# A change to a kernel

A Trainium2 kernel in Tile. Each change is traced through the code before it is run; then its result is given, and at the end why.

## The inputs

From the reference program:

~~~python
D_MODEL = 1024
BATCH = 1
SEQ = 256
DEPTH = 2
HEAD_DIM = 64
MIX_HEADS = 12
MIX_WIDTH = MIX_HEADS * HEAD_DIM
MEM_HEADS = 4
MEM_WIDTH = MEM_HEADS * HEAD_DIM
MEM_LEN = 256
CONV_WIDTH = 3
ROPE_DIM = HEAD_DIM // 4
ROPE_THETA = 500000.0
MOBA_BLOCK = 256
MOBA_TOPK = 3
MOBA_Q_CHUNK = 16
D_FF = 2816
N_EXPERTS = 8
TOP_K = 2
LN_EPS = 1e-5
N_A_LAYERS = DEPTH // 2
N_B_LAYERS = DEPTH - N_A_LAYERS
N_DENSE = (DEPTH + 1) // 2
N_MOE = DEPTH // 2
DEEPNORM_ALPHA = float((2 * DEPTH) ** 0.25)
DEEPNORM_BETA = float((8 * DEPTH) ** -0.25)
ATTN_SCALE = HEAD_DIM ** -0.5
kernel_name = 'hybrid_shortconv_moba_yoco_deepnorm_moe'
_drawn_inputs = setup_inputs
def setup_inputs(seed: int = 0) -> dict:
    key = jax.random.key(seed)
    ks = jax.random.split(key, 20)
    f32 = jnp.float32
    def nrm(k, shape, scale):
        return jax.random.normal(k, shape, f32) * scale
    x = nrm(ks[0], (BATCH, SEQ, D_MODEL), 1.0)
    mem = nrm(ks[1], (BATCH, MEM_LEN, D_MODEL), 1.0)
    offset = jax.random.randint(ks[2], (BATCH, 1), 0, 1024, dtype=jnp.int32)
    positions = offset + jnp.arange(SEQ, dtype=jnp.int32)[None, :]
    w_in_a = nrm(ks[3], (N_A_LAYERS, D_MODEL, 3 * MIX_WIDTH + MEM_WIDTH), D_MODEL ** -0.5)
    conv_a = nrm(ks[4], (N_A_LAYERS, CONV_WIDTH, MIX_WIDTH), CONV_WIDTH ** -0.5)
    w_q_b = nrm(ks[5], (N_B_LAYERS, D_MODEL, MIX_WIDTH + MEM_WIDTH), D_MODEL ** -0.5)
    w_kv_shared = nrm(ks[6], (D_MODEL, 2 * MIX_WIDTH), D_MODEL ** -0.5)
    w_mem_kv = nrm(ks[7], (DEPTH, D_MODEL, 2 * MEM_WIDTH), D_MODEL ** -0.5)
    w_o = nrm(ks[8], (DEPTH, MIX_WIDTH + MEM_WIDTH, D_MODEL), (MIX_WIDTH + MEM_WIDTH) ** -0.5 * DEEPNORM_BETA)
    ln1_g = 1.0 + nrm(ks[9], (DEPTH, D_MODEL), 0.02)
    ln1_b = nrm(ks[10], (DEPTH, D_MODEL), 0.02)
    ln2_g = 1.0 + nrm(ks[11], (DEPTH, D_MODEL), 0.02)
    ln2_b = nrm(ks[12], (DEPTH, D_MODEL), 0.02)
    w_gu_dense = nrm(ks[13], (N_DENSE, D_MODEL, 2 * D_FF), D_MODEL ** -0.5)
    w_down_dense = nrm(ks[14], (N_DENSE, D_FF, D_MODEL), D_FF ** -0.5 * DEEPNORM_BETA)
    w_router = nrm(ks[15], (N_MOE, D_MODEL, N_EXPERTS), D_MODEL ** -0.5)
    w_gu_moe = nrm(ks[16], (N_MOE, N_EXPERTS, D_MODEL, 2 * D_FF), D_MODEL ** -0.5)
    w_down_moe = nrm(ks[17], (N_MOE, N_EXPERTS, D_FF, D_MODEL), D_FF ** -0.5 * DEEPNORM_BETA)
    return {'x': x, 'mem': mem, 'positions': positions, 'w_in_a': w_in_a, 'conv_a': conv_a,
            'w_q_b': w_q_b, 'w_kv_shared': w_kv_shared, 'w_mem_kv': w_mem_kv, 'w_o': w_o,
            'ln1_g': ln1_g, 'ln1_b': ln1_b, 'ln2_g': ln2_g, 'ln2_b': ln2_b,
            'w_gu_dense': w_gu_dense, 'w_down_dense': w_down_dense, 'w_router': w_router,
            'w_gu_moe': w_gu_moe, 'w_down_moe': w_down_moe}
def setup_inputs(seed=0):
    import zlib
    import numpy as np
    out = dict(_drawn_inputs(seed))
    spreads = {}
    factors = {}
    for name, (base, spread) in spreads.items():
        noise = np.random.default_rng([zlib.crc32(name.encode()), seed]).standard_normal(out[name].shape)
        drawn = base * np.exp(spread * noise) if base else spread * noise
        out[name] = jnp.asarray(drawn.astype(out[name].dtype))
    for name, factor in factors.items():
        out[name] = (out[name] * factor).astype(out[name].dtype)
    return out
~~~

## The kernel

This version passes the check below. Parts that the changes do not touch are left out, as marked.

~~~python
from contextlib import ExitStack, contextmanager
import numpy as np
import concourse.bacc as _bacc
import concourse.bass as bass
import concourse.tile as tile
from concourse import mybir
from concourse._compat import with_exitstack
from concourse.bass_utils import run_bass_kernel_spmd
from concourse.masks import make_identity
F32 = mybir.dt.float32
F32R = mybir.dt.float32r
BF16 = mybir.dt.bfloat16
I32 = mybir.dt.int32
AF = mybir.ActivationFunctionType
OP = mybir.AluOpType
AX = mybir.AxisListType
P = 128
D = 1024
KT = 8
S = 256
TB = 2
HD = 64
MIX = 768
MEMW = 256
DFF = 2816
NF = DFF // P
NE = 8
HALF = 64
CAP = 96
PARTS = 3
PC = 2048
ALPHA = float(4 ** 0.25)
EPS = 1e-5
SCALE = 0.125
OFF = 1000.0
INV_FREQ = (1.0, 0.1939227432012558, 0.03760603070259094, 0.007292664609849453, 0.0014142135623842478,
            0.00027424818836152554, 5.3182957344688475e-05, 1.0313385246263351e-05)
@with_exitstack
def trunk_kernel(ctx: ExitStack, tc: tile.TileContext, x, mem, positions, w_in_a, conv_a, w_q_b,
# ... lines 40 to 42 left out
    pool = lambda n, **k: tc.tile_pool(name=n, bufs=1, **k)
    const = ctx.enter_context(pool("const"))
    ring = ctx.enter_context(pool("ring"))
    res = ctx.enter_context(pool("res"))
    small = ctx.enter_context(pool("small"))
    psum = ctx.enter_context(pool("psum", space=bass.MemoryType.PSUM))
    ctx.enter_context(tc.manual_schedule())
    def banks(n=2):
        return [psum.tile([P, 512], F32, name="pa", tag="pa", bufs=4) for _ in range(n)]
    def bank():
        return psum.tile([P, 512], F32, name="pb", tag="pb", bufs=4)
    def mm(o, l, r, start, stop=True):
        nc.tensor.matmul(o, l, r, start=start, stop=stop, skip_group_check=True)
    class Stream:
        def __init__(self):
            self.specs, self.parts, self.raw = [], {}, {}
            self.pools, self.split_pools, self.home = [], [], {}
            self.n_dma = self.n_hi = self.n_lo = self.n_got = self.n_done = 0
            self.held = False
            self.spare, self.lag = 0, 1
            self.n_split = 0
        def add(self, *specs):
            self.specs += specs
        def slots(self, pool, tag, bufs):
            self.pools.append([pool, tag, bufs, 0])
            return self.pools[-1]
        def split_slots(self, pool, tag, bufs):
            self.split_pools.append([pool, tag, bufs, 0, bufs])
            return self.split_pools[-1]
        def retire(self, p):
            p[2] = 0
        def drop(self, p):
            assert p[2] == p[3] == 0
        def load(self, limit=None):
            while self.n_dma < min(len(self.specs), limit or len(self.specs)):
                free = [p for p in self.pools if p[3] < p[2]]
                if not free:
                    return
                p = free[0]
                p[3] += 1
                src, dims = self.specs[self.n_dma]
                n = int(np.prod(dims))
                raw = p[0].tile([P, PC], F32, name="raw", tag=p[1], bufs=p[2])
                if len(dims) == 3 and dims[0] == 1:
                    nc.sync.dma_start(raw[:, :n].rearrange("p (b c) -> p b c", b=dims[1]), src[:, 0])
                elif len(dims) == 3:
                    v = raw[:, :n].rearrange("p (a b c) -> p a b c", a=dims[0], b=dims[1])
                    for s in range(dims[1]):
                        nc.sync.dma_start(v[:, :, s], src[:, :, s])
                else:
                    nc.sync.dma_start(raw[:, :n].rearrange("p (a b) -> p a b", a=dims[0]), src)
                self.raw[self.n_dma] = (raw, n, p)
                self.n_dma += 1
        def more(self):
            return self.n_hi < min(self.n_dma, self.n_split) and any(p[3] < p[2] for p in self.split_pools)
        def high(self):
            raw, n, _ = self.raw[self.n_hi]
            p = [p for p in self.split_pools if p[3] < p[2]][0]
            p[3] += 1
            self.home[self.n_hi] = p
            hi = p[0].tile([P, PC], F32R, name="hi", tag="hi" + p[1], bufs=p[2])
            nc.scalar.copy(hi[:, :n], raw[:, :n])
            self.parts[self.n_hi] = [hi[:, :n].rearrange("p (a b) -> p a b", a=self.specs[self.n_hi][1][0])]
            self.n_hi += 1
        def low(self):
            raw, n, p = self.raw.pop(self.n_lo)
            q = self.home[self.n_lo]
            lo = q[0].tile([P, PC], F32R, name="lo", tag="lo" + q[1], bufs=q[4])
            hi = self.parts[self.n_lo][0]
            v = lo[:, :n].rearrange("p (a b) -> p a b", a=hi.shape[1])
            (nc.gpsimd if self.spare > 0 else nc.vector).tensor_sub(
                v, raw[:, :n].rearrange("p (a b) -> p a b", a=hi.shape[1]), hi)
            self.spare -= 1
            self.parts[self.n_lo].append(v)
            self.n_lo += 1
            p[3] -= 1
            self.load()
        def pump(self):
            while not self.held:
                more = self.more()
                if more:
                    self.high()
                if self.n_lo < self.n_hi - (self.lag if self.n_hi < self.n_split else 0):
                    self.low()
                elif not more:
                    return
        def highs(self):
            while self.more():
                self.high()
        def step(self):
            if self.more():
                self.high()
                self.low()
        def lows(self):
            while self.n_lo < self.n_hi:
                self.low()
        def get(self, n=1):
            got = []
            for _ in range(n):
                while self.n_hi <= self.n_got:
                    self.high()
                while self.n_lo <= self.n_got:
                    self.low()
                got.append(self.parts.pop(self.n_got))
                self.n_got += 1
            return got
        def done(self):
            self.home.pop(self.n_done)[3] -= 1
            self.n_done += 1
            self.pump()
        def whole(self):
            assert self.n_got >= self.n_split and self.n_got < self.n_dma
            raw, n, _ = self.raw[self.n_got]
            self.n_got += 1
            return raw[:, :n].rearrange("p (a b) -> p a b", a=self.specs[self.n_got - 1][1][0])
        def passed(self):
            self.raw.pop(self.n_done)[2][3] -= 1
            self.n_done += 1
            self.load()
        @contextmanager
        def hold(self):
            self.held = True
            yield
            self.held = False
            self.pump()
    RAW, RAW2, MORE, SPLIT = 3, 4, 1, 3
    st = Stream()
    st.split_slots(ring, "", SPLIT)
    st.slots(ring, "raw", RAW)
    def rows(w):
        return w.rearrange("(k p) c -> p k c", p=P)
    def split(hi, lo, src):
        nc.scalar.copy(hi, src)
        nc.vector.tensor_sub(lo, src, hi)
    identf = const.tile([P, P], F32, name="identf")
    make_identity(nc, identf)
# ... lines 179 to 182 left out
    xh = act.tile([P, KT, S], F32R, name="xh", tag="xh")
    xl = act.tile([P, KT, S], F32R, name="xl", tag="xl")
    def trans_split(src, hi, lo, tb, halves=(0, 1)):
        for h in halves:
            pt = bank()
            for i in range(4):
                nc.tensor.transpose(pt[:, i * P:(i + 1) * P], src[:, (4 * h + i) * P:(4 * h + i + 1) * P],
                                    identf)
            ptv = pt.rearrange("p (a b) -> p a b", a=4)
            split(hi[:, 4 * h:4 * h + 4, tb * P:(tb + 1) * P], lo[:, 4 * h:4 * h + 4, tb * P:(tb + 1) * P], ptv)
    def last(gen, tasks=(), every=1):
        tasks, v = list(tasks), None
        for i, v in enumerate(gen):
            if i % every == every - 1 and tasks:
                t = tasks.pop(0)
                if t:
                    t()
        for t in tasks:
            if t:
                t()
        return v
# ... lines 204 to 206 left out
        for _ in range(n):
# ... lines 208 to 219 left out
    def prod_ts(dst, piece, ah, al, kt0=0, first=True, done=True, late=False, outer=False):
# ... lines 221 to 225 left out
        dst = list(enumerate(dst))
        for part in [[d] for d in dst] if outer else [dst]:
            start = first
            for i, term in enumerate(terms):
                for k, a, w in term:
                    for j, d in part:
                        mm(d, a(kt0 + k), w[:, k, j * 512:j * 512 + d.shape[-1]], start=start)
                    start = False
                if i + 1 < len(terms):
                    yield
        if done:
            st.done()
        yield
    def rsqrt(v, n):
        z = small.tile([P, n], F32, name="rs_z", tag="rs_z", bufs=2)
        i = small.tile([P, n], I32, name="rs_i", tag="rs_i", bufs=2)
        u = small.tile([P, n], F32, name="rs_u", tag="rs_u", bufs=2)
        nc.vector.tensor_scalar(i, v.bitcast(I32), 1, None, op0=OP.logical_shift_right)
        nc.vector.tensor_scalar(z.bitcast(I32), i, -1.0, float(0x5f3759df), op0=OP.mult, op1=OP.add)
        c = 1.0
        for _ in range(3):
            if n == 1:
                nc.vector.scalar_tensor_tensor(u, z, v, z, op0=OP.mult, op1=OP.mult)
            else:
                nc.vector.tensor_tensor(u, z, v, op=OP.mult)
                nc.vector.tensor_tensor(u, u, z, op=OP.mult)
            nc.vector.scalar_tensor_tensor(z, u, 3.0 / (c * c), z, op0=OP.subtract, op1=OP.mult)
            c = -0.5 * c ** 3
        nc.vector.tensor_scalar(z, z, c, None, op0=OP.mult)
        return z
    def ln_vectors(pool, g, b, tag="ln_gb", **k):
        t = pool.tile([P, 2, D], F32, name="ln_gb", tag=tag, **k)
        for i, v in enumerate((g, b)):
            nc.sync.dma_start(t[:, i], bass.AP(tensor=v.tensor, offset=v.offset, ap=[[0, P], [1, D]]))
        return t
    def ln_sums(dst, old, add):
        stats = small.tile([P, 2, 6], F32, name="ln_st", tag="ln_st", bufs=2)
        for h in range(2):
            sl = slice(h * 512, (h + 1) * 512)
            if add is not None:
                nc.vector.scalar_tensor_tensor(dst[:, sl], old[:, sl], ALPHA, add[h], op0=OP.mult, op1=OP.add)
            nc.vector.bn_stats(stats[:, h], dst[:, sl])
        return stats
    def ln_scale(mv, n):
        v = small.tile([P, n], F32, name="ln_v", tag="ln_v", bufs=2)
        nc.vector.tensor_scalar(v, mv[:, :, 1], EPS, None, op0=OP.add)
        return rsqrt(v, n)
    def ln_apply(dst, sl, mean, z, gb):
        nc.vector.scalar_tensor_tensor(dst[:, sl], dst[:, sl], mean, gb[:, 0, sl], op0=OP.subtract, op1=OP.mult)
        nc.vector.scalar_tensor_tensor(dst[:, sl], dst[:, sl], z, gb[:, 1, sl], op0=OP.mult, op1=OP.add)
    def ln_apply_gpsimd(dst, sl, mean, z, gb):
        nc.gpsimd.tensor_scalar(dst[:, sl], dst[:, sl], mean, z, op0=OP.subtract, op1=OP.mult)
        nc.gpsimd.tensor_mul(dst[:, sl], dst[:, sl], gb[:, 0, sl])
        nc.gpsimd.tensor_add(dst[:, sl], dst[:, sl], gb[:, 1, sl])
    def layer_norm(dst, old, add, gb, mid=None):
        mv = small.tile([P, 1, 2], F32, name="ln_mv", tag="ln_mv", bufs=2)
        stats = ln_sums(dst, old, add)
        if mid:
            mid()
        nc.vector.bn_aggr(mv[:, 0], stats)
        z = ln_scale(mv, 1)
        for h in range(2):
            ln_apply(dst, slice(h * 512, (h + 1) * 512), mv[:, 0, 0:1], z, gb)
    class Unit:
        def __init__(self, pool, q, k, v, causal, oh, ol):
            self.pool, self.q, self.k, self.v, self.causal, self.oh, self.ol = pool, q, k, v, causal, oh, ol
        def scores(self):
            mx = small.tile([P, 2, 2], F32, name="sm_m", tag="sm_m", bufs=2)
            sm = small.tile([P, 2, 2], F32, name="sm_s", tag="sm_s", bufs=2)
            self.p = []
            ps = []
            for qb in range(2):
                nk = P * (qb + 1) if self.causal else S
                s = bank()[:, :2 * nk].rearrange("p (h k) -> p h k", h=2)
                mm(s, self.q[:, qb * P:(qb + 1) * P], self.k[:, :, :nk], start=True)
                if self.causal:
                    mm(s[:, :, nk - P:nk], identb, maskb[:, None, :].to_broadcast([P, 2, P]), start=False)
                nc.vector.tensor_reduce(mx[:, qb], s, axis=AX.X, op=OP.max)
                ps.append((s, nk))
            nc.vector.tensor_scalar(mx, mx, -SCALE, None, op0=OP.mult)
            for qb, (s, nk) in enumerate(ps):
                p = self.pool.tile([P, 2, S], F32, name="prob", tag="prob", bufs=4)
                for h in range(2):
                    nc.scalar.activation(p[:, h, :nk], s[:, h], AF.Exp, bias=mx[:, qb, h:h + 1], scale=SCALE,
                                         accum_out=sm[:, qb, h:h + 1])
# ... lines 311 to 315 left out
        def transp(self):
            self.pt = []
            for h in range(2):
# ... lines 319 to 325 left out
                t = self.pool.tile([P, 2, S], F32, name="probT", tag="probT", bufs=4)
                tf = t.rearrange("p k q -> p (k q)")
                e = nc.scalar.copy if h == 0 else nc.vector.tensor_copy
                if self.causal:
                    e(t[:, 0], ps[:, 0:S])
                    e(t[:, 1, P:], ps[:, S + P:])
                else:
                    e(tf, ps)
                self.pt.append(t)
        def values(self):
            ps = bank()
            for kb in range(2):
                q0 = kb * P if self.causal else 0
                for h in range(2):
                    mm(ps[h * HD:(h + 1) * HD, q0:S], self.v[kb][:, h * HD:(h + 1) * HD],
                       self.pt[h][:, kb, q0:], start=(kb == 0))
            split(self.oh, self.ol, ps[:, :S])
    def cols(w, c0, n, ks=None):
        out, k = [], 0
        for q in ks or [PC // n] * (KT * n // PC):
            out.append((w[:, k:k + q, c0:c0 + n], (q, n)))
            k += q
        return out
    W_O_ORDER = ((0, 2, 6, 4), (6, 0, 2, 4))
    def wo_specs(l):
        return [(rows(w_o[l])[:, k:k + 2], (2, D)) for k in W_O_ORDER[l]]
# ... lines 352 to 354 left out
    NG = NF // 2
    TAIL = 3
# ... lines 357 to 361 left out
    def up_specs(g):
        return [(wg[:, 4 * i:4 * i + 4, :, g * 256:(g + 1) * 256], (4, 2, 256)) for i in range(2)]
    def down_spec(g):
        return (wd[:, 2 * g:2 * g + 2], (2, D))
# ... lines 366 to 373 left out
    CH = [[(0, 2), (2, 8), (10, 8), (18, 4)]] + [[(0, 8), (8, 8), (16, 6)]] * (NE - 1)
    wgu = [w_gu_moe[0, e].rearrange("(k p) (s f) -> p k s f", p=P, s=2) for e in range(NE)]
    wdn = [rows(w_down_moe[0, e]) for e in range(NE)]
    STEPS = [(e, c) for e in range(NE) for c in range(len(CH[e]))]
    def expert_up(e, c):
        f0, nf = CH[e][c]
        w, step = nf * P, PC // (2 * nf * P)
        return [(wgu[e][:, k:k + step, :, f0 * P:f0 * P + w], (step, 2, w)) for k in range(0, KT, step)]
    def expert_down(e, c):
        f0, nf = CH[e][c]
        return [(wdn[e][:, f0 + j:f0 + j + 2], (2, D)) for j in range(0, nf, 2)]
    def expert_specs():
        for i, s in enumerate(STEPS):
            st.add(*expert_up(*s))
            if i > 0:
                st.add(*expert_down(*STEPS[i - 1]))
        st.add(*expert_down(*STEPS[-1]))
    st.n_split = len(st.specs)
    expert_specs()
    more = ExitStack()
    raw1 = st.slots(more.enter_context(pool("more")), "raw1", 2)
    xt = res.tile([P, TB, D], F32, name="xt", tag="xt", bufs=2)
    for h in range(2):
        for tb in range(TB):
            nc.sync.dma_start(xt[:, tb, h * 512:(h + 1) * 512], x[0, tb * P:(tb + 1) * P, h * 512:(h + 1) * 512])
            if tb == 0:
                st.load(h + 1)
    st.load(4)
    mem_t = res.tile([P, TB, D], F32, name="xt", tag="xt", bufs=2)
    for h in range(2):
        for tb in range(TB):
            trans_split(xt[:, tb], xh, xl, tb, (h,))
            if tb == 0:
                st.high()
                st.lows()
    st.load()
    st.pump()
    mh = act.tile([P, KT, S], F32R, name="mh")
    ml = act.tile([P, KT, S], F32R, name="ml")
    qm = act.tile([P, 2, S], F32, name="qm")
    km = act.tile([P, 2, 2, S], F32, name="km")
    vm = act.tile([P, 2, MEMW], F32, name="vm")
    conv = st_mem.enter_context(pool("conv", side="right"))
    cT = conv.tile([P, 6, S], F32, name="cT")
    zT = conv.tile([P, 6, S + 2], F32, name="zT")
    yT = cT
    cw = conv.tile([P, 18], F32, name="cw")
    memT_h = conv.tile([P, KT, S], F32R, name="memT_h")
    memT_l = conv.tile([P, KT, S], F32R, name="memT_l")
    cw_in = conv.tile([18, P], F32, name="cw_in")
    nc.gpsimd.dma_start(cw_in, conv_a[0].rearrange("k (b p) -> (k b) p", p=P))
    nc.gpsimd.memset(zT[:, :, 0:2], 0.0)
    nc.gpsimd.memset(km[0:HD, :, 1, :], 0.0)
    nc.gpsimd.memset(km[HD:P, :, 0, :], 0.0)
    gb = ln_vectors(act, ln1_g[0], ln1_b[0])
    wr = const.tile([P, KT, NE], F32, name="wr")
    nc.gpsimd.dma_start(wr, rows(w_router[0]))
    iota = const.tile([P, PARTS, CAP], F32, name="iota")
    nc.gpsimd.iota(iota, pattern=[[CAP, PARTS], [1, CAP]], base=-int(OFF), channel_multiplier=0,
                   allow_small_or_imprecise_dtypes=True)
    ones = const.tile([P, P], F32, name="ones")
    nc.gpsimd.memset(ones, 1.0)
    before = const.tile([P, P], F32, name="before")
    nc.gpsimd.affine_select(before, ones, pattern=[[1, P]], compare_op=OP.is_gt, fill=0.0, base=0,
                            channel_multiplier=-1)
    lower = const.tile([P, TB, NE, NE], F32, name="lower")
    nc.gpsimd.memset(lower, 1.0)
    nc.gpsimd.affine_select(lower, lower, pattern=[[0, TB], [1, NE], [-1, NE]], compare_op=OP.is_gt, fill=0.0,
                            base=0, channel_multiplier=0)
    posi = const.tile([P, TB], I32, name="posi")
    nc.gpsimd.dma_start(posi, positions[0].rearrange("(t p) -> p t", p=P))
    def load_mem():
        for tb in range(TB):
            nc.sync.dma_start(mem_t[:, tb], mem[0, tb * P:(tb + 1) * P])
    v = last(prod_ws(5, 4, xh, xl), [None, None, load_mem])
    for h in range(2):
        nc.scalar.copy(cT[:, 2 * h:2 * h + 2], v[h])
    ptc = bank()
    nc.tensor.transpose(ptc[:, :18], cw_in, identf[:18, :18])
    nc.vector.tensor_copy(cw, ptc[:, :18])
    st.retire(raw1)
    v = last(prod_ws(2, 4, xh, xl))
    nc.scalar.copy(cT[:, 4:6], v[0])
    nc.vector.tensor_tensor(zT[:, 0:2, 2:], cT[:, 0:2], v[1], op=OP.mult)
    def conv_taps(i):
        nc.vector.tensor_scalar(yT[:, i], zT[:, i, 2:], cw[:, 12 + i:13 + i], None, op0=OP.mult)
        for k in (1, 0):
            nc.vector.scalar_tensor_tensor(yT[:, i], zT[:, i, k:k + S], cw[:, 6 * k + i:6 * k + i + 1],
                                           yT[:, i], op0=OP.mult, op1=OP.add)
# ... lines 463 to 468 left out
    v = last(prod_ws(1, 2, xh, xl), [lambda: conv_taps(0), None, lambda: conv_taps(1), None, lambda: conv_taps(2)])
    nc.scalar.copy(qm, v[0])
    def mem_keys(tasks=()):
        v = last(prod_ws(1, 2, memT_h, memT_l), tasks)
        nc.scalar.copy(km[0:HD, :, 0, :], v[0][0:HD])
        nc.scalar.copy(km[HD:P, :, 1, :], v[0][HD:P])
    def mem_values(tasks=(), tasks2=()):
        pv = bank()
        pc = st.get()[0]
        for mb in range(2):
            sl = slice(mb * P, (mb + 1) * P)
            last(prod_ts([pv[:, mb * MEMW:(mb + 1) * MEMW]], pc, lambda k: memT_h[:, k, sl],
                         lambda k: memT_l[:, k, sl], done=mb == 1), tasks2 if mb else tasks)
        nc.scalar.copy(vm.rearrange("p a b -> p (a b)"), pv)
    def mem_units(pool):
        return [Unit(pool, qm[:, i], km[:, i], [vm[:, kb, i * P:(i + 1) * P] for kb in range(2)], False,
                     mh[:, 6 + i], ml[:, 6 + i]) for i in range(2)]
# ... lines 486 to 492 left out
    def gate_out(v, i0):
        for h in range(len(v)):
            sl = slice(i0 + 2 * h, i0 + 2 * h + 2)
            nc.vector.tensor_tensor(yT[:, sl], yT[:, sl], v[h], op=OP.mult)
            split(mh[:, sl], ml[:, sl], yT[:, sl])
    v = last(prod_ws(2, 4, xh, xl), [None, None, None, units[0].transp, None, units[1].transp, units[0].values,
                                     units[1].values])
# ... lines 500 to 503 left out
    def wo_prod(l, dst, pc, i, tb, done, **kw):
        k0 = W_O_ORDER[l][i]
        sl = slice(tb * P, (tb + 1) * P)
        last(prod_ts(dst, pc, lambda k: mh[:, k0 + k, sl], lambda k: ml[:, k0 + k, sl], first=(i == 0), done=done,
                     **kw))
    x1 = res.tile([P, TB, D], F32, name="xt", tag="xt", bufs=2)
    more = ExitStack()
    raw1 = st.slots(more.enter_context(pool("more")), "raw1", 2)
    st.load()
    dst = [banks(), banks()]
    pcs = []
    for i in range(2):
        pcs += st.get()
        for tb in range(TB):
# ... lines 518 to 520 left out
        wo_prod(0, dst[0], pcs[i], i, 0, False, outer=(i == 3))
    st.lows()
    st.spare = 2
    layer_norm(x1[:, 0], xt[:, 0], dst[0], gb)
    for i in (2, 3):
        wo_prod(0, dst[1], pcs[i], i, 1, True, outer=(i == 3))
# ... lines 527 to 530 left out
        gb = ln_vectors(act, ln2_g[0], ln2_b[0])
# ... lines 532 to 537 left out
    def up(g):
        v = last(prod_ws(2, 4, xh, xl))
        sg = ffn.tile([P, 2, S], F32, name="sg", tag="sg", bufs=2)
        hh = ffn.tile([P, 2, S], F32R, name="hh", tag="hh", bufs=TAIL + 1)
        hl = ffn.tile([P, 2, S], F32R, name="hl", tag="hl", bufs=TAIL + 1)
        nc.scalar.activation(sg, v[0], AF.Silu)
        nc.vector.tensor_tensor(sg, sg, v[1], op=OP.mult)
        split(hh, hl, sg)
        hT[g] = (hh, hl)
    def down(g, pc, tb, done, **kw):
        hh, hl = hT[g]
        sl = slice(tb * P, (tb + 1) * P)
        last(prod_ts(dn[tb], pc, lambda k: hh[:, k, sl], lambda k: hl[:, k, sl], first=(g == 0), done=done,
                     **kw))
    posf = const.tile([P, TB], F32, name="posf")
    cs = const.tile([P, TB, 2, 8], F32, name="cs")
    sn = const.tile([P, TB, 2, 8], F32, name="sn")
    ang = const.tile([P, TB, 8], F32, name="ang")
    red = const.tile([P, TB, 8], F32, name="red")
# ... lines 557 to 589 left out
    x2 = res.tile([P, TB, D], F32, name="xt", tag="xt", bufs=2)
# ... lines 591 to 593 left out
    st.spare = 2
# ... lines 595 to 603 left out
    gb = ln_vectors(act, ln1_g[1], ln1_b[1])
    att = st_att.enter_context(pool("att1"))
    kb = att.tile([P, 6, 2, S], F32, name="kb")
    vb = att.tile([P, 2, MIX], F32, name="vb")
    qT = att.tile([P, 6, S], F32, name="qT")
    nc.gpsimd.memset(kb[0:HD, :, 1, :], 0.0)
    nc.gpsimd.memset(kb[HD:P, :, 0, :], 0.0)
    identb = att.tile([P, P], BF16, name="identb")
    make_identity(nc, identb)
    maskb = att.tile([P, P], BF16, name="maskb")
# ... lines 614 to 616 left out
    def token_prod(pt, pcs, tb, done=True, late=False):
        sl = slice(tb * P, (tb + 1) * P)
        for i, pc in enumerate(pcs):
            yield from prod_ts([pt[1][:, :MIX - 512] if i == 2 else pt[0]], pc, lambda k: xh[:, k, sl],
                               lambda k: xl[:, k, sl], kt0=4 * (i % 2), first=(i != 1), done=done and tb == 1,
                               late=(late and i == 0))
    def rope(pt, tb):
        t = att.tile([P, 12, HD], F32, name="roped", tag="roped", bufs=2)
        a = att.tile([P, 12, 2, 8], F32, name="rot")
# ... lines 626 to 636 left out
    def turn_heads(t, tb, i0, n, keys):
        ps = bank()
        for i in range(n):
            nc.tensor.transpose(ps[:, i * P:(i + 1) * P], t[:, (i0 + i) * P:(i0 + i + 1) * P], identf)
        v = ps[:, :n * P].rearrange("p (i t) -> p i t", i=n)
        sl = slice(tb * P, (tb + 1) * P)
        if keys:
            nc.vector.tensor_copy(kb[0:HD, i0:i0 + n, 0, sl], v[0:HD])
            nc.scalar.copy(kb[HD:P, i0:i0 + n, 1, sl], v[HD:P])
        else:
            nc.scalar.copy(qT[:, i0:i0 + n, sl], v)
    def turn_task(store, tb, i0, n, keys):
        return lambda: turn_heads(store[tb], tb, i0, n, keys)
    kt, qt = {}, {}
    pcs = st.get(3)
    for tb in range(TB):
        pt = banks()
        last(token_prod(pt, pcs, tb, late=(tb == 0)), [] if tb else [None] * 9 + [lambda: trans_split(x2[:, 1], xh, xl, 1)])
        kt[tb] = rope(pt, tb)
    v = last(prod_ws(1, 2, xh, xl), [None, turn_task(kt, 0, 0, 4, True), None, turn_task(kt, 0, 4, 2, True)])
    nc.scalar.copy(qm, v[0])
    units = mem_units(att)
    units += [Unit(att, qT[:, i], kb[:, i], [vb[:, k, i * P:(i + 1) * P] for k in range(2)], True,
# ... lines 660 to 671 left out
    def value_rows(tb, tasks):
        pt = banks()
        last(token_prod(pt, pcs, tb), tasks)
        nc.scalar.copy(vb[:, tb, :512], pt[0])
        nc.vector.tensor_copy(vb[:, tb, 512:], pt[1][:, :MIX - 512])
    u = units[2:]
    st.spare = 8
# ... lines 679 to 682 left out
    dst = [banks(), banks()]
# ... lines 684 to 704 left out
    st_att.close()
    early = ctx.enter_context(pool("early", side="right"))
    st.slots(early, "raw2", RAW2)
    st.load()
    x3 = res.tile([P, TB, D], F32, name="xt", tag="xt", bufs=2)
    wo_prod(1, dst[0], pcs[3], 3, 0, False, outer=True)
    st.spare = 8
    layer_norm(x3[:, 0], x2[:, 0], dst[0], gb)
    wo_prod(1, dst[1], pcs[2], 2, 1, True)
    wo_prod(1, dst[1], pcs[3], 3, 1, True, outer=True)
    st.lows()
    lg = small.tile([P, TB, NE], F32, name="lg")
    xf = {}
    def turn_rows(tb):
        xf[tb] = early.tile([P, KT, P], F32, name="xf", tag="y", bufs=3)
        for h in range(2):
            pt = bank()
            for i in range(4):
                nc.tensor.transpose(pt[:, i * P:(i + 1) * P], x3[:, tb, (4 * h + i) * P:(4 * h + i + 1) * P],
                                    identf)
            (nc.vector.tensor_copy if h else nc.scalar.copy)(
                xf[tb][:, 4 * h:4 * h + 4].rearrange("p a b -> p (a b)"), pt)
    def logits(tb):
        ps = bank()
        for k in range(KT):
            mm(ps[:, :NE], xf[tb][:, k], wr[:, k], start=(k == 0), stop=(k == KT - 1))
        (nc.vector.tensor_copy if tb else nc.scalar.copy)(lg[:, tb], ps[:, :NE])
    layer_norm(x3[:, 1], x2[:, 1], dst[1], gb, lambda: turn_rows(0))
    st.drop(split4)
    st1.close()
    moe = ctx.enter_context(pool("moe"))
    xth = moe.tile([P, TB, D], F32R, name="xth")
    xtl = res.tile([P, TB, D], F32R, name="xtl", tag="xt", bufs=2)
    raw3 = st.slots(moe, "raw3", 1)
    st.slots(moe, "raw5", MORE)
    st.slots(ring, "hi", SPLIT)
    st.slots(ring, "lo", SPLIT)
    st.load()
    T3 = [P, TB, NE]
    T4 = [P, TB, NE, NE]
    rt = lambda n, s=T3: moe.tile(s, F32, name=n)
    mx = rt("r_mx", [P, TB])
    pe, sel, rank, gates, slot = rt("r_p"), rt("r_sel"), rt("r_rank"), rt("r_gates"), rt("r_slot")
    g4, e4 = [moe.tile(T4, F32, name=n, tag="sT", bufs=5) for n in ("r_g4", "r_e4")]
    cnt = rt("r_cnt", [P, NE + 1])
    cnti = moe.tile([P, NE + 1], I32, name="r_cnti")
    counts = []
    def row_parts(tb):
        nc.scalar.copy(xth[:, tb], x3[:, tb])
        (nc.vector if tb else nc.gpsimd).tensor_sub(xtl[:, tb], x3[:, tb], xth[:, tb])
    def select():
        other, own = lg[:, :, None, :].to_broadcast(T4), lg[:, :, :, None].to_broadcast(T4)
        nc.vector.tensor_tensor(g4, other, own, op=OP.is_gt)
        nc.vector.tensor_tensor(e4, other, own, op=OP.is_equal)
        nc.vector.tensor_tensor(e4, e4, lower, op=OP.mult)
        nc.vector.tensor_tensor(g4, g4, e4, op=OP.add)
        nc.vector.tensor_reduce(rank, g4, axis=AX.X, op=OP.add)
        nc.vector.tensor_scalar(sel, rank, 2.0, None, op0=OP.is_lt)
    def number():
        ps = bank()
        mm(ps[:, 0:NE], before, sel[:, 0], start=True)
        mm(ps[:, NE:2 * NE], ones, sel[:, 0], start=False)
        mm(ps[:, NE:2 * NE], before, sel[:, 1], start=False)
        nc.vector.scalar_tensor_tensor(slot, sel, -OFF, ps[:, :2 * NE].rearrange("p (t e) -> p t e", t=TB),
                                       op0=OP.mult, op1=OP.add)
    pcs = [st.whole() for _ in range(2)]
    hd = {}
    def first_columns(pt, tb, k0, k1):
        for k in range(k0, k1):
            mm(pt, xf[tb][:, k], pcs[k // 4][:, k % 4], start=(k == 0))
    def first_hidden(tb, pt):
        h = moe.tile([P, 512], F32, name="h", tag="h", bufs=2)
        nc.scalar.activation(h[:, :256], pt[:, :256], AF.Silu)
        nc.vector.tensor_tensor(h[:, :256], h[:, :256], pt[:, 256:], op=OP.mult)
        hd[tb] = moe.tile([P, 2, 256], F32R, name="hd", tag="hd", bufs=2)
        split(hd[tb][:, 0], hd[tb][:, 1], h[:, :256])
    def router_gates():
        nc.vector.tensor_reduce(mx, lg, axis=AX.X, op=OP.max)
        nc.vector.tensor_tensor(pe, lg, mx[:, :, None].to_broadcast(T3), op=OP.subtract)
        nc.scalar.activation(pe, pe, AF.Exp)
        nc.vector.tensor_tensor(pe, pe, sel, op=OP.mult)
        nc.vector.tensor_reduce(mx, pe, axis=AX.X, op=OP.add)
        nc.vector.reciprocal(mx, mx)
        nc.vector.tensor_tensor(gates, pe, mx[:, :, None].to_broadcast(T3), op=OP.mult)
    def count():
        ps = bank()
        for tb in range(TB):
            mm(ps[:, :NE], ones, sel[:, tb], start=(tb == 0))
        nc.vector.tensor_copy(cnt[:, :NE], ps[:, :NE])
        nc.vector.tensor_reduce(cnt[:, NE:], ps[:, :NE], axis=AX.X, op=OP.max)
        nc.vector.tensor_copy(cnti, cnt)
    def load_counts():
        for e in range(NE + 1):
            counts.append(nc.values_load(cnti[0:1, e:e + 1], min_val=0, max_val=S))
    acc = x3
    BATCHES = ((0, 1), (2, 3, 4), (5, 6, 7))
    def experts(part):
        xg, oneh, turned, hs, hxs, hts, htxs, ys = {}, {}, {}, {}, {}, {}, {}, {}
        tasks = []
        def one_hots(es):
            so = moe.tile([P, TB, len(es), CAP], F32R, name="so", tag="so", bufs=2)
            g = moe.tile([P, KT, len(es), CAP], F32, name="xg", tag="xg", bufs=2)
            for tb in range(TB):
                for i, e in enumerate(es):
                    nc.vector.tensor_scalar(so[:, tb, i], iota[:, part], slot[:, tb, e:e + 1], None,
                                            op0=OP.is_equal)
            for i, e in enumerate(es):
                oneh[e] = so[:, :, i]
                xg[e] = g[:, :, i]
            return so, g
        def gather(so, g, k):
            ps = bank()
            n = so.shape[2] * CAP
            for j, src in enumerate((xth, xtl)):
                for tb in range(TB):
                    mm(ps[:, :n], src[:, tb, k * P:(k + 1) * P], so[:, tb].rearrange("p e s -> p (e s)"),
                       start=(j == 0 and tb == 0))
            (nc.vector.tensor_copy if k % 2 else nc.scalar.copy)(g[:, k].rearrange("p e s -> p (e s)"), ps[:, :n])
        def turn_hot(e):
            ps = bank()
            for tb in range(TB):
                nc.tensor.transpose(ps[:CAP, tb * P:(tb + 1) * P], oneh[e][:, tb].bitcast(F32), identf)
            turned[e] = moe.tile([P, TB, P], F32R, name="sT", tag="sT", bufs=5)
            nc.scalar.copy(turned[e][:CAP].rearrange("p t s -> p (t s)"), ps[:CAP, :TB * P])
        def batch_tasks(es):
            made = []
            return ([lambda: made.extend(one_hots(es))] + [lambda k=k: gather(*made, k) for k in range(KT)] +
                    [lambda e=e: turn_hot(e) for e in es])
        def some(n):
            for _ in range(min(n, len(tasks))):
                tasks.pop(0)()
        def up(e, c):
            w = CH[e][c][1] * 64
            g, (pg, pu) = xg[e], banks(2)
            pcs, k = [], 0
            while k < KT:
                pcs.append(st.whole())
                for i in range(pcs[-1].shape[1]):
                    for q in range(4):
                        o = q % 2 * 64
                        mm((pu if q > 1 else pg)[o:o + 64, :w], g[:, k, :HALF], pcs[-1][:, i, q * w:(q + 1) * w],
                           start=(k == 0))
                    k += 1
            h = moe.tile([P, 512], F32, name="h", tag="h", bufs=2)
# ... lines 849 to 852 left out
        def up_more(e, c, pcs):
            w = CH[e][c][1] * 64
            g, (px,) = xg[e], banks(1)
            k = 0
            for piece in pcs:
                for i in range(piece.shape[1]):
                    for q in range(4):
                        mm(px[32 * q:32 * q + 32, :w], g[:, k, HALF:], piece[:, i, q * w:(q + 1) * w],
                           start=(k == 0))
                    k += 1
            h = hxs[e, c]
            nc.scalar.activation(h[64:, :w], px[:64, :w], AF.Silu)
            nc.vector.tensor_tensor(h[64:, :w], h[64:, :w], px[64:, :w], op=OP.mult)
        def turn(e, c):
            n = CH[e][c][1] // 2
            h = hs.pop((e, c))
            t = hts[e, c] = moe.tile([P, 8, HALF], F32, name="hT", tag="hT", bufs=2)
            ps = bank()
            for j in range(n):
                nc.tensor.transpose(ps[:, j * P:(j + 1) * P], h[:, j * P:(j + 1) * P], identf)
            nc.scalar.copy(t[:, :2 * n].rearrange("p (b j) t -> p j b t", b=2),
                           ps[:, :n * P].rearrange("p (j b t) -> p j b t", j=n, b=2))
        def turn_more(e, c):
            n = CH[e][c][1] // 2
            h, t = hxs.pop((e, c)), htxs[e, c]
            ps = bank()
            for j in range(n):
                nc.tensor.transpose(ps[:, j * 64:(j + 1) * 64], h[64:, j * P:(j + 1) * P], identf[64:, 64:])
            nc.vector.tensor_copy(t[:, :2 * n].rearrange("p (b j) t -> p j b t", b=2),
                                  ps[:, :n * 64].rearrange("p (j b t) -> p j b t", j=n, b=2))
        def down_more(e, c, pcs):
            t, j = htxs.pop((e, c)), 0
            for piece in pcs:
                for i in range(piece.shape[1]):
                    for q in range(4):
                        mm(down.yx[32 * q:32 * q + 32, :256], t[:, j], piece[:, i, 256 * q:256 * q + 256],
                           start=(c == j == 0))
                    j += 1
            if c == len(CH[e]) - 1:
                for q in range(4):
                    nc.vector.tensor_copy(down.ya[HALF:CAP, 256 * q:256 * q + 256],
                                          down.yx[32 * q:32 * q + 32, :256])
        def down(e, c, pcs):
            t = hts.pop((e, c))
            j = 0
            for piece in pcs:
                for i in range(piece.shape[1]):
                    for q in range(2):
                        mm(down.y[64 * q:64 * q + 64], t[:, j], piece[:, i, 512 * q:512 * q + 512],
                           start=(c == j == 0))
                    j += 1
                st.passed()
        def rows_split(e):
            ya = down.ya
            yh, yl = [early.tile([P, D], F32R, name=n, tag="y", bufs=3) for n in ("yh", "yl")]
            for q in range(2):
                nc.scalar.copy(ya[:HALF, 512 * q:512 * q + 512], down.y[64 * q:64 * q + 64])
            split(yh[:CAP], yl[:CAP], ya[:CAP])
            ys[e] = yh, yl
        def scatter(e, tb, h):
            sl = slice(h * 512, (h + 1) * 512)
            ps = bank()
            for i in range(2):
                mm(ps, turned[e][:CAP, tb], ys[e][i][:CAP, sl], start=(i == 0))
            nc.vector.scalar_tensor_tensor(acc[:, tb, sl], ps, gates[:, tb, e:e + 1], acc[:, tb, sl],
                                           op0=OP.mult, op1=OP.add)
        def scatter_tasks(e):
            return [lambda tb=tb, h=h: scatter(e, tb, h) for h in range(2) for tb in range(TB)]
        def first_gather():
            ps = bank()
            for i in range(2):
                for tb in range(TB):
                    for j in range(2):
                        mm(ps[:, i * CAP:(i + 1) * CAP], hd[tb][:, j, i * P:(i + 1) * P], oneh[0][:, tb],
                           start=(i == tb == j == 0))
            hts[0, 0] = moe.tile([P, 8, HALF], F32, name="hT", tag="hT", bufs=2)
            htxs[0, 0] = moe.tile([P, 8, CAP - HALF], F32, name="hTx", tag="hTx", bufs=2)
            v = ps[:, :2 * CAP].rearrange("p (a b) -> p a b", a=2)
            nc.scalar.copy(hts[0, 0][:, :2], v[:, :, :HALF])
            nc.vector.tensor_copy(htxs[0, 0][:, :2], v[:, :, HALF:])
        def first_step(gathers):
            pt = banks(2)
            first_columns(pt[0], 0, 0, KT)
            logits(0)
            turn_rows(1)
            first_hidden(0, pt[0])
            logits(1)
            select()
            row_parts(1)
            row_parts(0)
            first_columns(pt[1], 1, 0, 6)
            number()
            count()
            first_columns(pt[1], 1, 6, KT)
            for _ in range(2):
                st.passed()
            for t in gathers[:1 + KT]:
                t()
            first_hidden(1, pt[1])
            load_counts()
        def first_acc():
            router_gates()
            for tb in range(TB):
                nc.vector.tensor_scalar(acc[:, tb], x3[:, tb], ALPHA, None, op0=OP.mult)
        def more_than_half(e):
            return tc.If(counts[e] > HALF + CAP * part)
        def turn_both(prev, same, also=None):
            if prev in hs:
                turn(*prev)
                htxs[prev] = moe.tile([P, 8, CAP - HALF], F32, name="hTx", tag="hTx", bufs=2)
            turns = same and prev in hxs
            if also:
                with more_than_half(e):
                    if turns:
                        turn_more(*prev)
                    also()
        def down_both(prev, same):
            pe_, pc_ = prev
            pcs = [st.whole() for _ in range(0, CH[pe_][pc_][1], 2)]
            if pc_ == 0:
                down.y, down.yx = bank(), bank()
                down.ya = early.tile([P, D], F32, name="ya", tag="y", bufs=3)
                nc.gpsimd.memset(down.ya[HALF:CAP], 0.0)
            with more_than_half(pe_):
                if prev in hxs:
                    turn_more(*prev)
                down_more(pe_, pc_, pcs)
            some(2)
            down(pe_, pc_, pcs)
        t = batch_tasks(BATCHES[0])
        prev = STEPS[0]
        if part == 0:
            first_step(t)
            tasks += [first_gather] + t[1 + KT:] + [first_acc]
        else:
            for f in t:
                f()
        for i, (e, c) in enumerate(STEPS):
            if (e, c) == (NE - 1, 2):
                st.retire(raw3)
            for b in BATCHES[1:]:
                if e == b[0] - 1 and c == 0:
                    tasks += batch_tasks(b)
            if part == 0 and i == 0:
                continue
            pcs = up(e, c)
            some(3)
            hxs[e, c] = moe.tile([P, 512], F32, name="hx", tag="hx", bufs=2)
            if i > 0:
                turn_both(prev, prev[0] == e, lambda: up_more(e, c, pcs))
            else:
                with more_than_half(e):
                    up_more(e, c, pcs)
            for _ in pcs:
                st.passed()
            if i > 0:
                down_both(prev, prev[0] == e)
                if prev[1] == len(CH[prev[0]]) - 1:
                    rows_split(prev[0])
                    tasks += scatter_tasks(prev[0])
            prev = e, c
        turn_both(prev, False)
        down_both(prev, False)
        rows_split(STEPS[-1][0])
        for t in tasks + scatter_tasks(STEPS[-1][0]):
            t()
    experts(0)
    st.drop(raw3)
    gb = ln_vectors(moe, ln2_g[1], ln2_b[1], tag="raw3")
    for part in range(1, PARTS):
        with tc.If(counts[NE] > CAP * part):
            expert_specs()
            st.load()
            experts(part)
    mv = small.tile([P, TB, 2], F32, name="ln_mv2")
    for tb in range(TB):
        nc.vector.bn_aggr(mv[:, tb], ln_sums(acc[:, tb], None, None))
    z = ln_scale(mv, TB)
    for tb in range(TB):
        for f, sl in ((ln_apply_gpsimd, slice(896, D)), (ln_apply, slice(0, 448)), (ln_apply, slice(448, 896))):
            f(acc[:, tb], sl, mv[:, tb, 0:1], z[:, tb:tb + 1], gb)
            nc.sync.dma_start(out[0, tb * P:(tb + 1) * P, sl], acc[:, tb, sl])
def kernel(**inputs):
    nc = _bacc.Bacc("TRN2", target_bir_lowering=False, num_devices=1)
    arrays, aps = {}, {}
    for name, a in inputs.items():
        a = np.ascontiguousarray(np.asarray(a))
        arrays[f"in_{name}_dram"] = a
        aps[name] = nc.dram_tensor(f"in_{name}_dram", a.shape, mybir.dt.from_np(a.dtype),
                                   kind="ExternalInput").ap()
    shape = tuple(np.shape(inputs["x"]))
    out = nc.dram_tensor("out_0_dram", shape, F32, kind="ExternalOutput").ap()
    with tile.TileContext(nc) as tc:
        trunk_kernel(tc, out=out, **aps)
    r = run_bass_kernel_spmd(nc, [arrays], core_ids=[0])
    return r.results[0]["out_0_dram"]
~~~

## The check

Each version is built for the chip and then run in the instruction-level simulator with its race detector on. The run must end, and the outputs must be finite and agree with the reference within bounds. A version can fail by a data race, a semaphore race, a deadlock, NaN or inf, wrong values, a read of memory that it has not written, or a refusal by the build. The simulator fills memory that was never written with NaN and refuses most reads of bytes that still belong to an earlier tile. Tile gives a tile its slot at its first write; tiles of one tag take their slots in the order in which the code first writes them, while other ready work may be reordered; a deadlock over slots is found when the kernel is built. The race detector takes semaphore waits and drains, with what follows from them, as order. Queue order serves between TensorE's matmuls and transposes, except in the row-tile case below; on another engine it does not order a compute instruction's write after an earlier compute instruction's read, whatever the distance. It also counts as data races, when nothing orders them, two engines on one PSUM bank and 32-partition quadrant, reads included; two matmuls from different row tiles of one tiling mode into one bank and quadrant; and two Pool instructions in which different Q7 cores both read or both write the same 16 partitions, the cores being counted from each operand's start partition. A wait on an engine's compute instruction covers its earlier compute instructions. Most reads of SBUF or PSUM bytes last written under another tensor's name are refused, padding included.

## Change 1, to the kernel above

~~~diff
--- before.py
+++ after.py
@@ -270,11 +270,13 @@
         v = small.tile([P, n], F32, name="ln_v", tag="ln_v", bufs=2)
         nc.vector.tensor_scalar(v, mv[:, :, 1], EPS, None, op0=OP.add)
         return rsqrt(v, n)
-    def ln_apply(dst, sl, mean, z, gb):
-        nc.vector.scalar_tensor_tensor(dst[:, sl], dst[:, sl], mean, gb[:, 0, sl], op0=OP.subtract, op1=OP.mult)
+    def ln_apply(dst, sl, mean, z, gb, src=None):
+        src = dst if src is None else src
+        nc.vector.scalar_tensor_tensor(dst[:, sl], src[:, sl], mean, gb[:, 0, sl], op0=OP.subtract, op1=OP.mult)
         nc.vector.scalar_tensor_tensor(dst[:, sl], dst[:, sl], z, gb[:, 1, sl], op0=OP.mult, op1=OP.add)
-    def ln_apply_gpsimd(dst, sl, mean, z, gb):
-        nc.gpsimd.tensor_scalar(dst[:, sl], dst[:, sl], mean, z, op0=OP.subtract, op1=OP.mult)
+    def ln_apply_gpsimd(dst, sl, mean, z, gb, src=None):
+        src = dst if src is None else src
+        nc.gpsimd.tensor_scalar(dst[:, sl], src[:, sl], mean, z, op0=OP.subtract, op1=OP.mult)
         nc.gpsimd.tensor_mul(dst[:, sl], dst[:, sl], gb[:, 0, sl])
         nc.gpsimd.tensor_add(dst[:, sl], dst[:, sl], gb[:, 1, sl])
     def layer_norm(dst, old, add, gb, mid=None):
@@ -889,9 +891,10 @@
                            start=(c == j == 0))
                     j += 1
             if c == len(CH[e]) - 1:
+                yh, yl, ya = ys[e]
                 for q in range(4):
-                    nc.vector.tensor_copy(down.ya[HALF:CAP, 256 * q:256 * q + 256],
-                                          down.yx[32 * q:32 * q + 32, :256])
+                    nc.vector.tensor_copy(ya[HALF:CAP, 256 * q:256 * q + 256], down.yx[32 * q:32 * q + 32, :256])
+                split(yh[HALF:CAP], yl[HALF:CAP], ya[HALF:CAP])
         def down(e, c, pcs):
             t = hts.pop((e, c))
             j = 0
@@ -903,12 +906,10 @@
                     j += 1
                 st.passed()
         def rows_split(e):
-            ya = down.ya
-            yh, yl = [early.tile([P, D], F32R, name=n, tag="y", bufs=3) for n in ("yh", "yl")]
+            yh, yl, _ = ys[e]
             for q in range(2):
-                nc.scalar.copy(ya[:HALF, 512 * q:512 * q + 512], down.y[64 * q:64 * q + 64])
-            split(yh[:CAP], yl[:CAP], ya[:CAP])
-            ys[e] = yh, yl
+                sl = slice(512 * q, 512 * q + 512)
+                split(yh[:HALF, sl], yl[:HALF, sl], down.y[64 * q:64 * q + 64])
         def scatter(e, tb, h):
             sl = slice(h * 512, (h + 1) * 512)
             ps = bank()
@@ -971,8 +972,11 @@
             pcs = [st.whole() for _ in range(0, CH[pe_][pc_][1], 2)]
             if pc_ == 0:
                 down.y, down.yx = bank(), bank()
-                down.ya = early.tile([P, D], F32, name="ya", tag="y", bufs=3)
-                nc.gpsimd.memset(down.ya[HALF:CAP], 0.0)
+            if pc_ == len(CH[pe_]) - 1:
+                ys[pe_] = [early.tile([P, D], t, name=n, tag="y", bufs=3)
+                           for n, t in (("yh", F32R), ("yl", F32R), ("ya", F32))]
+                for t in ys[pe_][:2]:
+                    nc.gpsimd.memset(t[HALF:CAP].bitcast(F32), 0.0)
             with more_than_half(pe_):
                 if prev in hxs:
                     turn_more(*prev)
@@ -1016,22 +1020,29 @@
         rows_split(STEPS[-1][0])
         for t in tasks + scatter_tasks(STEPS[-1][0]):
             t()
+    def finish():
+        y = moe.tile([P, TB, D], F32, name="y_out", tag="raw5", bufs=MORE)
+        mv = small.tile([P, TB, 2], F32, name="ln_mv2", tag="ln_mv2", bufs=1)
+        for tb in range(TB):
+            nc.vector.bn_aggr(mv[:, tb], ln_sums(acc[:, tb], None, None))
+        z = ln_scale(mv, TB)
+        for tb in range(TB):
+            for f, sl in ((ln_apply_gpsimd, slice(896, D)), (ln_apply, slice(0, 448)), (ln_apply, slice(448, 896))):
+                f(y[:, tb], sl, mv[:, tb, 0:1], z[:, tb:tb + 1], gb, acc[:, tb])
+                nc.sync.dma_start(out[0, tb * P:(tb + 1) * P, sl], y[:, tb, sl])
     experts(0)
     st.drop(raw3)
     gb = ln_vectors(moe, ln2_g[1], ln2_b[1], tag="raw3")
-    for part in range(1, PARTS):
-        with tc.If(counts[NE] > CAP * part):
+    finish()
+    with tc.If(counts[NE] > CAP):
+        expert_specs()
+        st.load()
+        experts(1)
+        with tc.If(counts[NE] > 2 * CAP):
             expert_specs()
             st.load()
-            experts(part)
-    mv = small.tile([P, TB, 2], F32, name="ln_mv2")
-    for tb in range(TB):
-        nc.vector.bn_aggr(mv[:, tb], ln_sums(acc[:, tb], None, None))
-    z = ln_scale(mv, TB)
-    for tb in range(TB):
-        for f, sl in ((ln_apply_gpsimd, slice(896, D)), (ln_apply, slice(0, 448)), (ln_apply, slice(448, 896))):
-            f(acc[:, tb], sl, mv[:, tb, 0:1], z[:, tb:tb + 1], gb)
-            nc.sync.dma_start(out[0, tb * P:(tb + 1) * P, sl], acc[:, tb, sl])
+            experts(2)
+        finish()
 def kernel(**inputs):
     nc = _bacc.Bacc("TRN2", target_bir_lowering=False, num_devices=1)
     arrays, aps = {}, {}
~~~

### Trace

1. The hunks in order.
 - `ln_apply` and `ln_apply_gpsimd` gain `src`, read by the first instruction only.
 - `down_more` on the last chunk writes `ya[HALF:CAP]` from `down.yx`, then splits it into `yh[HALF:CAP]` and `yl[HALF:CAP]`, inside the If.
 - `rows_split` splits straight from PSUM `down.y` into rows 0 to 63.
 - `down_both` no longer makes `ya` at chunk 0. At the last chunk it makes `yh`, `yl`, `ya` (tag "y", three slots) and Pool zeroes rows 64 to 95 of the first two.
 - The tail becomes `finish()`, with `y_out` on tag "raw5". It is called once before the Ifs and once inside the outer If, and part 2 is nested in part 1.

2. `src`: `layer_norm` passes none, so `src = dst` and those calls are unchanged. In `finish`, `dst` is `y[:, tb]` and `src` is `acc[:, tb]`. The later instructions use `dst` for input and output, and each has the first one's output as writer. The slices 896:1024, 0:448 and 448:896 cover all 1024 columns, so each DMA reads written bytes.

3. Who writes `yh` and `yl` before `scatter` reads `ys[e][i][:CAP, sl]`, rows 0 to 95? Rows 64 to 95 get `nc.gpsimd.memset(t[HALF:CAP].bitcast(F32), 0.0)` over all columns, outside the If. Rows 0 to 63 get the two 512-column splits in `rows_split`. If the If is taken, rows 64 to 95 are overwritten from `ya`, whose four 256-column copies cover 1024 columns first. Nothing reads `ya` rows 0 to 63 now. When the count is at most 64, zero rows meet zero one-hots.

4. Zero order: Pool memset, then in the If ScalarE writes `yh` and VectorE writes `yl`, both tracked by Tile on the same tiles. On TensorE the scatter reads later. The Pool memsets start at partition 64 with 32 partitions, always the same start, so the same cores write the same rows for each expert. No other Pool instruction touches tag "y".

5. Is the tag "y" rotation a deadlock? First writes run xf0, xf1, then yh, yl, ya per expert. Two slots of expert e stay held until all four scatters of e are emitted; `ya` is released after the If. For e+1, `yh` can take the slot of `ya`, but `yl` and `ya` need `yh` and `yl` of e freed. So all four scatters of e must be written before the memset in `down_both((e+1, last))`, which is two tasks earlier than before, since `some(2)` comes after the memset. The queue must be counted.

6. Part 0 start: `batch_tasks((0,1))` has 1+8+2 = 11 tasks; `first_step` uses 9. Then `tasks` = first_gather, two turn_hot, first_acc = 4. Step (0,1): 4 → 1 after `some(3)`, 0 after `some(2)`. Steps (0,2) and (0,3): 0.
 Step (1,0): batch (2,3,4) adds 12; `some(3)` leaves 9; `down_both((0,3))` allocates expert 0's tiles, and xf0, xf1 were last read in `first_step`; `some(2)` leaves 7; four scatters make 11.
 Step (1,1): 8, 6. Step (1,2): 3, 1. Step (2,0): no batch; `some(3)` takes the last scatter, 0. Only then comes `down_both((1,2))`. The scatter is emitted just in time.

7. Middle and last: scatters of 1 are added at (2,0) and gone in (2,1) (4 → 1 → 0). At (4,0) batch (5,6,7) adds 12 → 9 → 7, plus 4 = 11; (4,1) 8, 6; (4,2) 3, 1; (5,0) 0 before `down_both((4,2))`. Scatters of 6 are added at (7,0) and done in (7,1), before the final `down_both((7,2))`. In parts 1 and 2 the first batch runs whole at the start, and from (1,0) the counts are the same; each part drains the queue at its end. So the rotation has no cycle.

8. `ya` first written inside an If: does this hold a slot wrongly? `px` and `ps` in `up_more` and `turn_more` are also first written inside such Ifs, and `ya` is written and read only there. The later tile waits on its release.

9. Operands of the new `split` in `rows_split`: for q=1, ScalarE reads `down.y[64:128]` and writes `yh[:64]`. VectorE subtracts with `down.y[64:128]` in PSUM and `yh[:64]` in SBUF. Only one input is in PSUM, which the Trainium skill's PSUM page allows. Do the differing start partitions matter? Its VectorE page gives the hang and the compiler refusal for two SBUF inputs in different quadrants; here only one is in SBUF. In `down_more` both SBUF inputs start at 64.

10. PSUM conflict: VectorE's subtract for q=0 depends on ScalarE's `yh`, so those two reads of one bank are ordered. ScalarE's q=1 read and VectorE's q=0 read are on quadrants 2-3 against 0-1, which do not collide. The `down.yx` reads stay on VectorE, and TensorE's earlier writes are waited for.

11. Is the Pool memset through `bitcast(F32)` on an F32R tile legal? It is an SBUF write of 4-byte zeros, exact in either format. `oneh[e][:, tb].bitcast(F32)` shows the view exists on a slice, and `z.bitcast(I32)` is an output view. Whether a builder check wants F32R producers is not shown.

12. `y_out` on "raw5": shape 2×1024 fp32 = 8192 bytes, equal to `raw` of 2048 fp32, one slot. After `experts(0)` every raw was `passed()`, so p[3] is 0 and the slot is free once its readers end. `finish` fills and stores it. In the If, `st.load` puts a raw in raw5, which waits for the stores to finish.

13. Two writes of `out` in DRAM: if the If is taken, the first stores end before the raw5 load starts. An expert's up and down pieces far outnumber the pools' slots, so raw5 is used. The second `y_out` reuses that slot after the raw's readers, and its stores follow its writes. The chain of waits orders both stores.

14. Values: the first `finish` leaves `acc` intact, so parts 1 and 2 add to the unnormalised sum. WAR on `acc` against Pool and VectorE reads is Tile's. `gb` sits in "raw3", retired and dropped, so no raw takes it. `mv` has bufs=1 and its second tile waits for the first's readers. Part 2 implies part 1, since `> 192` implies `> 96`, so nesting keeps the same work. The inner If returns with all pieces passed, so raw5 is free again.

15. Names: `finish` closes over `gb` after its reassignment; the comprehension's `t` is local; `ys[pe_]` is set before `down_more` and `rows_split` use it.

16. Weighing: no fault found. The riskiest new access is the early memset of `yl` for e+1, against scatters of e still queued. It is closed by `some(3)` after `up` at (2,0) and (5,0), which empties the queue before `down_both`. What remains open is a builder check on the F32R view or on the mixed PSUM and SBUF starts. The forecast is a pass.

Verdict before the run: it passes the check (chance of passing: 82 in 100).

### Result

The version passed the check. It also gave the right result on a Trainium2 chip.

## Why change 1 passed

A near version deadlocked:

~~~text
DeadlockException: Deadlock detected!
Tile yl_5187 (needed by I-5190, InstMemset from kernel.py::978) is waiting for a slot of tag 'y' of pool 'early' (bufs=3); all of that tag's slots are held by yh_4546, yh_5186, yl_4547.
If the tiles on a line above must be live at the same time, raise bufs= for their tag or give some of them another tag.
  line 1055, in kernel: with tile.TileContext(nc) as tc:
~~~

From that version to this one:

~~~diff
--- before.py
+++ after.py
@@ -973,4 +973,5 @@
             if pc_ == 0:
                 down.y, down.yx = bank(), bank()
+            if pc_ == len(CH[pe_]) - 1:
                 ys[pe_] = [early.tile([P, D], t, name=n, tag="y", bufs=3)
                            for n, t in (("yh", F32R), ("yl", F32R), ("ya", F32))]
~~~

Three tiles of tag "y" now belong to each expert, with `bufs=3`, so expert e+1's `yl` can be first written only after `yh` or `yl` of expert e is released. That needs all four scatters of e to stand earlier in the code. The line that secures it is `if pc_ == len(CH[pe_]) - 1:`. It puts the tiles and the memsets at the last chunk's `down_both`, reached in the next expert's first step.

By then the queue holds no scatter of the expert before. In part 0 it holds 11 tasks after (1,0), 6 after (1,1) and 1 after (1,2); `some(3)` at (2,0) issues that last scatter before `down_both((1,2))`.

Without that line, the allocation falls under `if pc_ == 0:`. `down_both((1,0))` then runs in step (1,1), when `some(3)` has left 8 tasks, all four scatters of expert 0 among them. Even an expert with no batch queued would have one of four left. The message fits: `yl_5187`, needed by an `InstMemset`, waits while `yh_4546`, `yl_4547` and `yh_5186` hold the slots. Likely these are expert 0's pair and expert 1's `yh`; the message names no expert.

The deciding rule comes from the code and the message: one of a tag's slots must be free before that tag's next tile is first written.

The trace in hindsight. Steps 5 to 7 decided it: they named the memset of `yl` for the next expert as the tight spot and counted the queue to zero at (2,0) and (5,0). The recount gives the same numbers: 4, 1, 0 at (0,1); 12, 9, 7, 11 at (1,0); 8, 6; 3, 1; 0. Step 12's 8192 bytes and step 14's 192 also hold.



The pass settles for the build and the simulator what step 11 left open about `t[HALF:CAP].bitcast(F32)`, and step 9's mixed PSUM and SBUF starts. The chip run, reported separately, gave the right result with both. No step rests on left-out lines.

To carry over. When a change moves the first write of rotating tiles earlier against a queue of deferred tasks, count that queue at the new place and check that every reader of the previous set has already been issued. Count the trip with the longest queue.
